# A change to a kernel

A Trainium2 kernel in raw Bass. Each change is traced through the code before it is run; then its result is given, and at the end why.

## The inputs

From the reference program:

~~~python
D_MODEL = 1024
BATCH = 1
SEQ = 256
DEPTH = 1
D_MIX = D_MODEL
MLSTM_WIDTH = D_MIX // 2
MLSTM_HEADS = 4
MLSTM_HEAD_DIM = MLSTM_WIDTH // MLSTM_HEADS
MLSTM_CHUNK = 64
CONV_WIDTH = 4
POOL_WIDTH = D_MIX - MLSTM_WIDTH
POOL_WINDOWS = (2, 4, 8, 16)
POOL_GROUPS = len(POOL_WINDOWS)
POOL_GROUP_DIM = POOL_WIDTH // POOL_GROUPS
N_IN = 4 * MLSTM_WIDTH + 2 * MLSTM_HEADS + POOL_WIDTH
N_EXPERTS = 32
TOP_K = 4
D_FF = D_MODEL
SWIGLU_LIMIT = 7.0
SWIGLU_ALPHA = 1.702
EXPERT_BLOCK = 128
EPS = 1e-5
FOX_HEADS = 8
FOX_HEAD_DIM = 128
FOX_WIDTH = FOX_HEADS * FOX_HEAD_DIM
FOX_BLOCK = 128
GDN_HEADS = 8
GDN_HEAD_K = 128
GDN_HEAD_V = 128
GDN_K_WIDTH = GDN_HEADS * GDN_HEAD_K
GDN_V_WIDTH = GDN_HEADS * GDN_HEAD_V
GDN_CONV = 4
GDN_CONV_CH = 2 * GDN_K_WIDTH + GDN_V_WIDTH
GDN_CHUNK = 64
D_FF_2 = 2816
FFN_CONV = 3
EPS_2 = 1e-6
D_IN = sum(IN_SIZES)
_drawn_inputs = setup_inputs
def setup_inputs(seed=0):
    out = dict(first_inputs(seed))
    for name, value in second_inputs(seed + 1).items():
        if name != "x":
            out[name + "_2"] = value
    return out
def setup_inputs(seed=0):
    import zlib
    import numpy as np
    out = dict(_drawn_inputs(seed))
    spreads = {}
    factors = {'ig_b': 64.0, 'b_gate': 8.0, 'b_up': 8.0, 'b_down': 8.0, 'gdn_norm_2': 3.723}
    for name, (base, spread) in spreads.items():
        noise = np.random.default_rng([zlib.crc32(name.encode()), seed]).standard_normal(out[name].shape)
        drawn = base * np.exp(spread * noise) if base else spread * noise
        out[name] = __import__('jax').numpy.asarray(drawn.astype(out[name].dtype))
    for name, factor in factors.items():
        out[name] = (out[name] * factor).astype(out[name].dtype)
    return out
~~~

## The kernel

This version passes the check below. Parts that the changes do not touch are left out, as marked.

~~~python
from contextlib import ExitStack
import numpy as np
import concourse.bass as bass
from concourse import mybir
F32 = mybir.dt.float32
F32R = mybir.dt.float32r
I32 = mybir.dt.int32
U32 = mybir.dt.uint32
ALU = mybir.AluOpType
ACT = mybir.ActivationFunctionType
AX = mybir.AxisListType
P = 128
D = 1024
S = 256
NT = S // P
KC = D // P
SLOTS = 6
PIECE = 4096
# ... lines 19 to 24 left out
class Ring:
    def __init__(self, sem, tag, buf, first=0, slots=SLOTS):
        self.buf, self.slots = buf, slots
        self.loaded = [sem(f"{tag}_loaded{s}") for s in range(slots)]
        self.first = first
# ... lines 30 to 32 left out
    def slot(self, g):
        s = g % self.slots
        return self.buf[0][:, s, :] if s < 2 else self.buf[1][:, s - 2, :]
    def load(self, eng, g, dst, src):
        eng.dma_start(dst, src).then_inc(self.loaded[g % self.slots], 16)
    def landed(self, pe, g):
        pe.wait_ge(self.loaded[g % self.slots], 16 * (self.nth(g) + 1))
class Banks:
    def __init__(self, sem, tag, ps):
        self.ps = ps
        self.full = [sem(f"{tag}_full{b}") for b in range(8)]
        self.free = [sem(f"{tag}_free{b}") for b in range(8)]
        self.uses = [0] * 8
        self.at = {}
        self.turn = 0
    def plan(self, *keys):
        for key in keys:
            b = self.turn % 8
            self.turn += 1
            self.at[key] = (b, self.uses[b])
            self.uses[b] += 1
    def claim(self, pe, key):
        b, n = self.at[key]
        if n > 0:
            pe.wait_ge(self.free[b], n)
        return self.ps[:, b, :]
    def filled(self, last, key):
        last.then_inc(self.full[self.at[key][0]], 1)
    def take(self, eng, key):
        b, n = self.at[key]
        eng.wait_ge(self.full[b], n + 1)
        return self.ps[:, b, :]
    def release(self, last, key):
        last.then_inc(self.free[self.at[key][0]], 1)
    def moved(self, eng, key):
        b, n = self.at[key]
        eng.wait_ge(self.free[b], n + 1)
    def done(self, eng, key):
# ... lines 71 to 78 stand in the diff
        for q, key in enumerate(keys):
            self.units.append((g, kind, q, key))
    def raw(self, u):
        g, kind, q, _ = self.units[u]
        p = self.ring.slot(g)
        if kind == "columns":
            return p.rearrange("p (c n) -> p c n", c=KC)[:, :, q * P:(q + 1) * P]
        if kind == "up":
            return p.rearrange("p (c h n) -> p c h n", c=KC, h=2)[:, :, q // 2, (q % 2) * P:(q % 2 + 1) * P]
        return p[:, q * D:(q + 1) * D].rearrange("p (c n) -> p c n", c=KC)
    def buf(self, which, u):
        return which[:, u % self.BUFS, :]
    def unnamed(self, u):
        return sum(self.units[w][3] is None for w in range(u + 1))
# ... lines 93 to 99 stand in the diff
        key = self.units[u][3]
        if key is None:
            last.then_inc(self.sem("unit_used"), 1)
        else:
            self.banks.filled(last, key)
    def ahead(self, eng, who, n):
        for u in range(self.emitted.get(who, 0), min(n + self.BUFS, len(self.units))):
            self.emitted[who] = u + 1
            g, _, q, _ = self.units[u]
            hi = self.buf(self.high, u).rearrange("p (c n) -> p c n", c=KC)
            lo = self.buf(self.low, u).rearrange("p (c n) -> p c n", c=KC)
            if who == "high":
                if u >= self.BUFS:
                    self.used(eng, u - self.BUFS)
# ... lines 114 to 127 stand in the diff
    def __call__(self, ins):
        self.n += 1
        ins.then_inc(self.sem, 1)
        self.wait()
    def mark(self, ins):
        self.n += 1
        ins.then_inc(self.sem, 1)
    def wait(self):
        self.eng.wait_ge(self.sem, self.n)
def keep_busy(pe, bank, ones, n):
    for _ in range(n):
# ... lines 139 to 141 left out
def build(nc, A, out):
    top = ExitStack()
    sems = {}
    def sem(name):
        if name not in sems:
            sems[name] = top.enter_context(nc.semaphore(name))
        return sems[name]
    def sb(name, shape, dt=F32, stack=None):
        return (stack or top).enter_context(nc.sbuf_tensor(name, shape, dt))
    with top:
# ... lines 152 to 157 stand in the diff
        tri = sb("tri", [P, P])
        ones = sb("ones", [P, 2 * P])
        sel = sb("sel", [8, 8, P], F32R)
# ... lines 161 to 163 left out
        prm1 = sb("prm1", [P, P])
        prm2 = sb("prm2", [P, P])
        passes = sb("passes", [1, 2], I32)
# ... lines 167 to 189 stand in the diff
        banksC = Banks(sem, "bankC", ps)
        with ExitStack() as b:
            phase_b(nc, A, sem, lambda n, s, dt=F32: sb(n, s, dt, b), ring, banks, locals())
        ab.close()
        high = sb("high", [P, Units.BUFS, D], F32R)
# ... lines 195 to 201 stand in the diff
            yg = [sb("yg_" + w, [P, KC, S], F32R, ce) for w in ("high", "low")]
            X = sb("X", [P, NT, HG, P], stack=ce)
            fv = sb("fv", [P, NT, 512], stack=ce)
            with ExitStack() as c:
                phase_c(nc, A, sem, lambda n, s, dt=F32: sb(n, s, dt, c), ringC, banksC, k, locals())
            with ExitStack() as e:
                phase_e(nc, A, sem, lambda n, s, dt=F32: sb(n, s, dt, e), ringC, banksC, k, locals())
        with ExitStack() as d:
            phase_d(nc, A, out, sem, lambda n, s, dt=F32: sb(n, s, dt, d), ringC, banksC, k, locals())
P1 = dict(norm1_g=0, norm2_g=8, head_norm_g=16, pool_scale=20, conv_w=24)
P2 = dict(norm_mix_2=0, norm_ffn_2=8, gdn_norm_2=16, gdn_conv_w_2=17)
class Kit:
    def __init__(self, nc, sem, ident, ones, stat, x, xn, hT):
        self.nc, self.sem, self.ident, self.ones, self.stat = nc, sem, ident, ones, stat
        self.x, self.xn, self.hT = x, xn, hT
# ... lines 217 to 235 left out
    def mean(self, v, chain, tag, c, r, eps):
        v.wait_ge(self.sem("norm_squares"), self.squares_by(tag)[0])
        v.tensor_scalar(c, c, 1.0 / D, eps, ALU.mult, ALU.add).then_inc(self.sem("norm_mean"), 1)
        v.wait_ge(self.sem("norm_root"), self.nth(tag))
    def squares(self, act, tag, n, junk, before=None):
# ... lines 241 to 249 left out
    def scale(self, v, chain, tag, n, eps, order=None):
# ... lines 251 to 259 left out
    def row_root(self, act, tag, n, t):
# ... lines 261 to 264 left out
        act.activation(c, r, ACT.Sqrt, bias=c, scale=1.0 / D).then_inc(self.sem("norm_root"), 1)
    def row_half(self, v, tag, n, t, eps):
        c = self.stat[:, 4 * n + t:4 * n + t + 1]
        v.wait_ge(self.sem("norm_squares"), self.half_squares_by(tag)[t])
        v.tensor_scalar(c, c, 1.0 / D, eps, ALU.mult, ALU.add).then_inc(self.sem("norm_mean"), 1)
# ... lines 270 to 275 left out
    def row_scale(self, v, chain, tag, n, t, order=None):
# ... lines 277 to 307 left out
    def evacuate(self, v, banks, tag, g, pairs=range(KC // 2)):
# ... lines 309 to 316 left out
def load_extra(sp, A, ringX, p, e):
    w = A[("w_gate", "w_up")[p // 2]][0]
    ringX.load(sp, p, ringX.slot(p).rearrange("p (c n) -> p c n", c=4),
               w[bass.ds(e, 1), (p % 2) * 512:(p % 2 + 1) * 512, :].rearrange("a (c p) n -> p (a c) n", p=P))
class Pieces:
    SLOTS = 8
    SPARE = 3
    ROUND = 4
# ... lines 325 to 336 stand in the diff
        return n - (sum(q < n for q in self.LATE) if first else self.SPARE)
    def holder(self, m):
        return [n for n in range(m + self.SPARE + 1) if n not in self.LATE][m]
    def at(self, n, first):
        return self.nth(n, first) % self.SLOTS
    def place(self, n, first):
        return self.spare[self.LATE.index(n)] if self.is_spare(n, first) else self.places[self.at(n, first)]
    def arrival(self, n, first):
        return self.spare_loaded if self.is_spare(n, first) else self.loaded[self.at(n, first)]
    def load(self, sp, A, n, e, first=False):
        m, h = n % self.PER // 2, n % 2
        sp.dma_start(self.place(n, first), A[("w_gate", "w_up", "w_down")[m]][0][bass.ds(e, 1), h * 512:(h + 1) * 512, :]
                     .rearrange("a (p c) n -> p (a c n)", p=P)).then_inc(self.arrival(n, first), 16)
    def landed(self, pe, n, rnd):
        first = rnd is None
        s, per_round = self.at(n, first), self.ROUND * self.PER // self.SLOTS
        if self.is_spare(n, first):
            pe.wait_ge(self.spare_loaded, 16 * self.SPARE)
        elif first:
            pe.wait_ge(self.loaded[s], 16 * (self.before[s] + 1 + self.nth(n, first) // self.SLOTS))
        else:
            pe.wait_ge(self.loaded[s], 16 * (self.before[s] + 1 + self.nth(n, first) // self.SLOTS) + 16 * per_round * rnd)
        return self.place(n, first).rearrange("p (c n) -> p c n", c=4)
# ... lines 360 to 366 left out
        bank = banks.take(v, (tag, c // 2))
        v.wait_ge(k.sem(tag + "_high"), c // 2 * 2 + 2)
        last = v.scalar_tensor_tensor(low[:, c, :], bank[:, c % 2 * S:(c % 2 + 1) * S], g[:, c:c + 1],
                                      high[:, c, :].bitcast(F32), ALU.mult, ALU.subtract)
# ... lines 371 to 376 left out
        bank = banks.take(act, (tag, c // 2))
# ... lines 378 to 384 left out
def phase_a(nc, A, sem, sb, ring, banks, k, env):
    x, xn, hT, ident, tri, ustrict, ones, sel = (env[n] for n in "x xn hT ident tri ustrict ones sel".split())
    prow1, prow2, prm1, prm2, slot, iota_cap, passes, f8, e4, iota_e, fold = (
# ... lines 388 to 393 stand in the diff
        return (extra if of is None else of)[:, slot, at:at + n].rearrange("p (%s) -> p %s" % (" ".join(names), " ".join(names)),
                                                   **dict(zip(names, shape)))
    part_sums = sb("part_sums", [P, S])
    qkT = part(0, 0, 8, S)
    rows = part(1, 0, 10, S, of=spare)[0:4]
    pool_w = part(1, 10 * S, 4, P, of=spare)
    wg = part(1, 12 * S, KC, 32, of=spare)
    tcount = part(1, 13 * S, S, of=spare)
    yT = part(0, 0, KC, S, of=spare)
    vext = part(0, KC * S, NT, NH, P + 1, of=spare)
    og = part(1, 12 * S, NT, W)
    pa = part(1, 0, 4, S)
    pb = part(1, 4 * S, 4, S)
    inv = part(1, 8 * S, 4, S)
    uT = yT[:, 0:4, :]
    DT = part(0, 8 * S, NT, NH, S)
    hm = qkT[:, 0:4, :].rearrange("p (t a) (b d) -> p t (a b) d", t=NT, b=2)
    sel_plain = part(1, 0, 8, P)[0:8]
    den = sb("den", [P, NT, NH])
    bst = sb("bst", [P, NT * NH, 6])
    mv = sb("mv", [P, NT * NH, 2])
    rs = sb("rs", [P, NT * NH])
    FX, AB, E, L, LF, B, C, M, NM, EM = range(10)
# ... lines 417 to 425 left out
    cnt = sb("cnt", [1, NE])
    cm = sb("cm", [1, 4])
# ... lines 428 to 437 stand in the diff
        return ring.slot(g).rearrange("p (c n) -> p c n", c=KC)
    with nc.Block() as block:
        @block.sync
        def _(sp):
# ... lines 442 to 454 left out
            for n in range(2):
# ... lines 456 to 459 left out
                if n == 0:
                    sp.dma_start(pool_w[:, :, :], A["pool_w"][0].rearrange("g c d -> c g d")).then_inc(sem("pool_w_in"), 16)
# ... lines 462 to 466 left out
                    sp.dma_start(wr[:, :, :].rearrange("p (k c) n -> p k c n", k=2),
                                 A["w_router"][0].rearrange("(k p c) n -> p k c n", k=2, c=4)).then_inc(sem("wr_in"), 16)
# ... lines 469 to 480 stand in the diff
            act.wait_ge(sem("consts"), 1)
            k.prepare(act)
# ... lines 483 to 509 stand in the diff
                banks.release(last, ("o", t))
            for g in range(4):
# ... lines 512 to 540 left out
        def _(g):
# ... lines 542 to 547 left out
            g.affine_select(out=ident[:, :], in_=ones[:, 0:P], compare_op=ALU.is_equal, fill=0.0, base=0,
                            pattern=[[-1, P]], channel_multiplier=1).then_inc(sem("consts"), 1)
            g.affine_select(out=tri[:, :], in_=ones[:, 0:P], compare_op=ALU.is_ge, fill=0.0, base=0,
                            pattern=[[1, P]], channel_multiplier=-1).then_inc(sem("consts"), 1)
            g.affine_select(out=ustrict[:, :], in_=ones[:, 0:P], compare_op=ALU.is_gt, fill=0.0, base=0,
                            pattern=[[1, P]], channel_multiplier=-1).then_inc(sem("consts"), 1)
            g.affine_select(out=sel_plain, in_=sel_plain, compare_op=ALU.is_equal, fill=0.0, base=0,
                            pattern=[[-1, 8], [0, P]], channel_multiplier=1).then_inc(sem("consts"), 1)
            g.iota(iota_cap[:, :, :], pattern=[[0, 2], [1, CAP]], base=0, channel_multiplier=0,
                   allow_small_or_imprecise_dtypes=True).then_inc(sem("consts"), 1)
            g.iota(iota_e[:, :], pattern=[[1, NE]], base=0, channel_multiplier=0,
                   allow_small_or_imprecise_dtypes=True).then_inc(sem("consts"), 1)
            g.iota(tcount[:, :], pattern=[[1, S]], base=1, channel_multiplier=0,
# ... lines 561 to 566 stand in the diff
                                tri[:, :].unsqueeze(1).to_broadcast([P, NH, P]), ALU.mult)\
                    .then_inc(sem("decay_masked"), 1)
            for j in range(2):
                banks.moved(g, ("u", j))
            g.wait_ge(sem("inv"), 4)
            g.wait_ge(sem("consts"), 8)
# ... lines 573 to 580 left out
            g.tensor_tensor(inv[:, :, :], inv[:, :, :], uT[:, :, :], ALU.subtract).then_inc(sem("pooled"), 1)
        @block.vector
        def _(v):
            chain = Chain(v, sem("dveA"))
            k.scale(v, chain, "n1", 0, EPS1)
            bank = banks.take(v, "prm1")
            last = v.tensor_copy(prm1[:, 0:56], bank[:, 0:56])
# ... lines 588 to 603 stand in the diff
            chain(v.tensor_tensor_scan(rows[:, B, :], ones[0:4, :], rows[:, LF, :], 0.0, ALU.mult, ALU.add))
            last = v.scalar_tensor_tensor(rows[:, C, :], bank[0:4, 0:S], gb[:, 0:1], rows[:, B, :],
                                          ALU.add, ALU.subtract)
            banks.release(last, "gates")
            banks.moved(v, "gates")
            chain(v.tensor_tensor_scan(rows[:, M, :], rows[:, C, :], rows[:, C, :], 0.0, ALU.max, ALU.max))
            v.scalar_tensor_tensor(rows[:, NM, :], rows[:, M, :], -1.0, rows[:, B, :], ALU.mult, ALU.subtract)\
# ... lines 611 to 616 stand in the diff
                        o = (c % 2) * S
                        w = prm1[:, 24 + 8 * (3 - i) + c:25 + 8 * (3 - i) + c]
                        if i == 0:
# ... lines 620 to 625 left out
                    if i < 3:
                        chain.wait()
# ... lines 628 to 632 left out
            for h in range(NH):
                if h % 2 == 0:
                    bank = banks.take(v, ("mb", h // 2))
                for t in range(NT):
                    o = (h % 2) * S
                    last = v.tensor_scalar(DT[:, t, h, t * P:], bank[:, o + t * P:o + S],
# ... lines 639 to 648 stand in the diff
                banks.release(last, ("v", t))
            v.wait_ge(sem("decay_masked"), NT)
            for h in range(NH):
                bank = banks.take(v, ("sc", h))
# ... lines 653 to 658 stand in the diff
                    pair = bank[:, 0:2 * (P + 1)].rearrange("p (h d) -> p h d", h=2)
                    dd = den[:, j, 2 * hp:2 * hp + 2]
                    em = ccol[:, 8 + 4 * j + 2 * hp:8 + 4 * j + 2 * hp + 2].unsqueeze(2)
                    chain(v.scalar_tensor_tensor(dd.unsqueeze(2), pair[:, :, P:P + 1], -1.0, em, ALU.mult, ALU.max))
                    chain(v.tensor_tensor(dd.unsqueeze(2), pair[:, :, P:P + 1], dd.unsqueeze(2), ALU.max))
# ... lines 664 to 672 left out
            chain.wait()
            for n in range(NT * NH):
                chain.mark(v.bn_aggr(mv[:, n, :], bst[:, n, :]))
            chain.wait()
# ... lines 677 to 682 left out
            chain.wait()
# ... lines 684 to 714 left out
            chain.wait()
            for t in range(NT):
                chain.mark(v.max_index(i8[:, t, :], v8[:, t, :], lg[:, t, :]))
            chain.wait()
            chain(v.tensor_copy(f8[:, :, :], i8[:, :, :]))
            v.tensor_scalar(f8[:, :, 7:8], v8[:, :, 0:1], -1.0, None, ALU.mult).then_inc(sem("v8neg"), 1)
            for q in range(TOPK):
# ... lines 722 to 731 left out
                if q < TOPK - 1:
                    chain.wait()
# ... lines 734 to 756 left out
        def _(pe):
# ... lines 758 to 767 left out
            pe.wait_ge(sem("consts"), 4)
# ... lines 769 to 774 left out
            few_columns("gr", wg, "n1")
            banks.moved(pe, "gr")
            pe.wait_ge(sem("fold"), 1)
            bank = banks.claim(pe, "gates")
            for n in range(2):
# ... lines 780 to 804 stand in the diff
            for n, r in enumerate((C, EM)):
                for t in range(NT):
                    o = 8 * n + 4 * t
                    last = pe.transpose(bank[:, o:o + 4], rows[:, r, t * P:(t + 1) * P], ident[0:4, 0:4])
            banks.filled(last, "cols")
            for h in range(NH):
                if h % 2 == 0:
                    bank = banks.claim(pe, ("mb", h // 2))
                last = pe.matmul(bank[:, (h % 2) * S:(h % 2 + 1) * S], sel_plain[0:4, h, :], rows[:, M, :],
# ... lines 814 to 822 stand in the diff
                bank = banks.claim(pe, ("sc", h))
# ... lines 824 to 844 stand in the diff
                banks.moved(pe, ("sc", h))
            for j in range(NT):
                for hp in range(2):
                    bank = banks.claim(pe, ("num", j, hp))
                    for h in (2 * hp, 2 * hp + 1):
                        for i in range(j + 1):
                            o = (h % 2) * (P + 1)
# ... lines 852 to 857 stand in the diff
                outs[n, t] = banks.claim(pe, ("out", n, t))
                for c in range(4, KC):
                    if n == t == 0 and c % 2 == 0:
                        banks.moved(pe, ("pool", c // 2 - 2))
                    pe.matmul(outs[n, t], yT[:, c, t * P:(t + 1) * P], piece(OUT0 + n)[:, c, :],
# ... lines 863 to 914 left out
            gather_rows(pe, banks.ps[:, ROWS_BANK, :], env["pick"], xn).then_inc(banks.full[ROWS_BANK], 1)
# ... lines 916 to 922 left out
def phase_b(nc, A, sem, sb, ring, banks, env):
    x, xn, ident, ones, prm1, slot, gate, iota_cap, passes, btab, f8, e4, iota_e, fold = (
        env[n] for n in "x xn ident ones prm1 slot gate iota_cap passes btab f8 e4 iota_e fold".split())
# ... lines 926 to 928 left out
    pieces = env["pieces"]
# ... lines 930 to 943 left out
    first = list(banks.uses)
    def bank_claim(pe, use, i):
        b, nth = use
        pe.wait_ge(banks.free[b], first[b] + uses[b] * i + nth)
        return banks.ps[:, b, :]
    def bank_take(eng, use, i):
        b, nth = use
        eng.wait_ge(banks.full[b], first[b] + uses[b] * i + nth + 1)
        return banks.ps[:, b, :]
    def bank_moved(eng, use, i):
        b, nth = use
        eng.wait_ge(banks.free[b], first[b] + uses[b] * i + nth + 1)
    def bank_done(eng, use, n):
        b, nth = use
        eng.wait_ge(banks.full[b], first[b] + uses[b] * (n - 1) + nth + 1)
    def bank_full(last, use):
        last.then_inc(banks.full[use[0]], 1)
    def bank_free(last, use):
        last.then_inc(banks.free[use[0]], 1)
    def total(t, h):
        return banks.ps[:, SUM + 2 * t + h, :]
    def passes_of(eng):
        eng.wait_ge(sem("passes"), 2)
        return eng.value_load(passes[0:1, 0:1], min_val=1, max_val=S // CAP)
    with nc.Block() as block:
        @block.sync
        def _(sp):
# ... lines 971 to 1000 left out
        def _(v):
# ... lines 1002 to 1007 left out
            v.tensor_scalar(hot[:, 0, :], ones[0:96, 0:CAP], fold[0:96, 0:1], None, ALU.mult).then_inc(sem("hot"), 1)
# ... lines 1009 to 1014 left out
            def weights(q):
# ... lines 1016 to 1018 left out
                chain.wait()
# ... lines 1020 to 1027 left out
            def picks(e, p):
                for t in range(NT):
                    v.tensor_scalar(pick[:, t, :], iota_cap[:, 0, :], slot[:, t, bass.ds(e, 1)],
                                    pass0[:, bass.ds(p, 1)], ALU.subtract, ALU.is_equal).then_inc(sem("picks"), 1)
# ... lines 1032 to 1070 left out
                    v.tensor_tensor(x[:, t, c], total(t, h), env["gain"][:, c], ALU.mult).then_inc(sem("gained"), 1)
# ... lines 1072 to 1087 left out
        def _(act):
# ... lines 1089 to 1118 left out
        def _(pe):
# ... lines 1120 to 1142 left out
            pe.wait_ge(sem("btab_in"), 48)
# ... lines 1144 to 1201 left out
HG = 4
# ... lines 1203 to 1222 left out
def plan_units(units):
    g = 0
    def piece(kind, keys):
        nonlocal g
        units.plan(g, kind, keys)
        g += 1
# ... lines 1229 to 1250 left out
def columns(pe, units, banks, u, keys, xh, xl, before=None):
# ... lines 1252 to 1261 left out
def rows(pe, units, banks, u, keys, xh, xl, before=None):
    bank = [banks.claim(pe, key) for key in keys]
    for q in range(4):
# ... lines 1265 to 1267 left out
        for t in range(NT):
            for c in range(2):
# ... lines 1270 to 1272 left out
                kc = 2 * q + c
# ... lines 1274 to 1281 left out
        bank = banks.claim(pe, keys[t])
        a = slice(t * P, (t + 1) * P)
        for kc in range(KC):
# ... lines 1285 to 1305 left out
def phase_c(nc, A, sem, sb, ring, banks, k, env):
    x, xn, hT, ident, tri, ones, sel, prm2, units, hTh, hTl, yf, yg, prm1, prow1, prow2, stat = (
        env[n] for n in "x xn hT ident tri ones sel prm2 units hTh hTl yf yg prm1 prow1 prow2 stat".split())
# ... lines 1309 to 1321 left out
    X, fv = env["X"], env["fv"]
# ... lines 1323 to 1369 left out
    with nc.Block() as block:
        @block.sync
        def _(sp):
# ... lines 1373 to 1387 left out
        def _(act):
            chain = Chain(act, sem("actC"))
            def ahead(n):
                units.ahead(act, "high", n)
# ... lines 1392 to 1395 left out
            act.copy(wg2_high, wg2).then_inc(sem("wg2_high"), 1)
# ... lines 1397 to 1400 left out
            def gate_rows():
# ... lines 1402 to 1417 left out
                act.copy(row_high[:, GC:BETA + 1, :], rowp[:, :, :]).then_inc(sem("row_high"), 1)
                act.copy(row_high[:, NEGC, :], temp[:, TB, :]).then_inc(sem("row_high"), 1)
# ... lines 1420 to 1425 left out
            for hg in range(2):
                u0 = UNITS_GROUP * hg
                for w in range(3):
                    if hg and w == 1:
                        delta_high(0)
                    for j in range(2):
# ... lines 1432 to 1437 left out
                        part = gT[:, w, 2 * j:2 * j + 2, :]
                        act.activation(part, part, ACT.Silu).then_inc(sem("g_silu"), 1)
# ... lines 1440 to 1529 left out
        def _(g):
            chain = Chain(g, sem("poolC"))
            g.wait_ge(sem("norm_scaled"), k.scaled("nm") + NT)
            units.ahead(g, "low1", -2)
            g.memset(X[:, :, :, :], 0.0).then_inc(sem("wg2_zeroed"), 1)
            chain(g.memset(eps2[:, :], EPS2))
# ... lines 1536 to 1542 stand in the diff
                m = P // (2 * b)
                chain(g.memset(odd, -1.0))
                chain(g.affine_select(out=odd, in_=odd, compare_op=ALU.is_ge, fill=0.0, base=0,
# ... lines 1546 to 1554 left out
            chain.wait()
# ... lines 1556 to 1579 left out
        def _(v):
# ... lines 1581 to 1586 left out
            v.tensor_scalar(c1, c1, 1.0 / D, EPS1, ALU.mult, ALU.add).then_inc(sem("norm_mean"), 1)
            units.ahead(v, "low0", 0)
            v.wait_ge(sem("wg2_high"), 1)
            v.tensor_tensor(wg2_low, wg2, wg2_high.bitcast(F32), ALU.subtract).then_inc(sem("wg2_low"), 1)
# ... lines 1591 to 1618 left out
            def conv(w, name, hg, halves=(0, 1)):
                for j in halves:
                    units.ahead(v, "low0", UNITS_GROUP * hg + 4 * w + 2 * j + 2)
                    bank = banks.take(v, (name, hg, j))
                    for i in range(4):
# ... lines 1624 to 1634 left out
                        if i < 3:
                            chain.wait()
# ... lines 1637 to 1645 left out
            for hg in range(2):
# ... lines 1647 to 1652 left out
                if hg == 0:
                    v.wait_ge(sem("row_high"), 2)
                    v.tensor_tensor(row_low[:, GC:BETA + 1, :], rowp[:, :, :], row_high[:, GC:BETA + 1, :].bitcast(F32),
                                    ALU.subtract).then_inc(sem("row_low"), 1)
                    v.tensor_tensor(row_low[:, NEGC, :], temp[:, TB, :], row_high[:, NEGC, :].bitcast(F32),
                                    ALU.subtract).then_inc(sem("row_low"), 1)
# ... lines 1659 to 1672 left out
                for j in range(4):
                    v.wait_ge(sem("ss_root"), 4 * hg + j + 1)
                    part = gT[:, j // 2, 2 * (j % 2):2 * (j % 2) + 2, :].rearrange("p h s -> p (h s)")
# ... lines 1676 to 1756 left out
        def _(pe):
# ... lines 1758 to 1939 left out
def phase_e(nc, A, sem, sb, ring, banks, k, env):
    x, hT, ident, ones, prm2, prow1, prow2, units, hTh, hTl, yf, yg = (
        env[n] for n in "x hT ident ones prm2 prow1 prow2 units hTh hTl yf yg".split())
# ... lines 1943 to 1945 left out
    part = sb("part", [P, 2, 512])
# ... lines 1947 to 1953 left out
    with nc.Block() as block:
        @block.sync
        def _(sp):
# ... lines 1957 to 1963 left out
        def _(act):
# ... lines 1965 to 1994 left out
        def _(g):
            units.ahead(g, "low1", 4 * UP0 + 3)
        @block.vector
        def _(v):
            def ahead(n):
                units.ahead(v, "low0", n)
# ... lines 2001 to 2037 left out
        def _(pe):
# ... lines 2039 to 2059 left out
def phase_d(nc, A, out, sem, sb, ring, banks, k, env):
    x, xn, hT, ident, prm2, prow1, prow2, units, hTh, hTl = (
        env[n] for n in "x xn hT ident prm2 prow1 prow2 units hTh hTl".split())
# ... lines 2063 to 2066 left out
    gain = sb("gain_final", [P, D])
# ... lines 2068 to 2073 left out
    with nc.Block() as block:
        @block.sync
        def _(sp):
# ... lines 2077 to 2092 left out
        def _(act):
# ... lines 2094 to 2112 left out
        def _(g):
# ... lines 2114 to 2121 left out
        def _(v):
# ... lines 2123 to 2168 left out
        def _(pe):
# ... lines 2170 to 2202 left out
def kernel(**inputs):
# ... lines 2204 to 2206 left out
    arrays, A = {}, {}
    for name in INS:
        a = np.ascontiguousarray(inputs[name])
        arrays[f"in_{name}"] = a
        A[name] = nc.dram_tensor(f"in_{name}", a.shape, mybir.dt.from_np(a.dtype), kind="ExternalInput").ap()
# ... lines 2212 to 2215 left out
~~~

## The check

Each version is built for the chip and then run in the instruction-level simulator with its race detector on. The run must end, and the outputs must be finite and agree with the reference within bounds. A version can fail by a data race, a semaphore race, a deadlock, NaN or inf, wrong values, a read of memory that it has not written, or a refusal by the build. The simulator fills memory that was never written with NaN and refuses most reads of bytes that still belong to an earlier tile. The race detector takes semaphore waits and drains, with what follows from them, as order. Queue order serves between TensorE's matmuls and transposes, except in the row-tile case below; on another engine it does not order a compute instruction's write after an earlier compute instruction's read, whatever the distance. It also counts as data races, when nothing orders them, two engines on one PSUM bank and 32-partition quadrant, reads included; two matmuls from different row tiles of one tiling mode into one bank and quadrant; and two Pool instructions in which different Q7 cores both read or both write the same 16 partitions, the cores being counted from each operand's start partition. A wait on an engine's compute instruction covers its earlier compute instructions. Most reads of SBUF or PSUM bytes last written under another tensor's name are refused, padding included.

## Change 1, to the kernel above

~~~diff
--- before.py
+++ after.py
@@ -71,8 +71,10 @@
         self.take(eng, key)
 class Units:
     BUFS = 4
-    def __init__(self, sem, ring, banks, high, low):
+    def __init__(self, sem, ring, banks, high, low, splits):
         self.sem, self.ring, self.banks, self.high, self.low = sem, ring, banks, high, low
+        self.before = {who: len(splits.at[who]) for who in splits.at}
+        self.used_before = splits.unnamed(len(splits.units) - 1)
         self.units = []
         self.emitted = {}
     def plan(self, g, kind, keys):
@@ -93,7 +95,7 @@
     def used(self, eng, u):
         key = self.units[u][3]
         if key is None:
-            eng.wait_ge(self.sem("unit_used"), self.unnamed(u))
+            eng.wait_ge(self.sem("unit_used"), self.used_before + self.unnamed(u))
         else:
             self.banks.done(eng, key)
     def finish(self, last, u):
@@ -114,14 +116,69 @@
                 eng.wait_ge(self.ring.loaded[g % self.ring.slots], landed_c(g))
                 eng.copy(hi, self.raw(u)).then_inc(self.sem("high_split"), 1)
             elif who == ("low0", "low1")[u % 2]:
-                eng.wait_ge(self.sem("high_split"), u + 1)
+                eng.wait_ge(self.sem("high_split"), self.before["high"] + u + 1)
                 eng.tensor_tensor(lo, self.raw(u), hi.bitcast(F32), ALU.subtract).then_inc(self.sem(who + "_split"), 1)
     def ready(self, pe, u):
-        pe.wait_ge(self.sem("low%d_split" % (u % 2)), u // 2 + 1)
+        pe.wait_ge(self.sem("low%d_split" % (u % 2)), self.before["low%d" % (u % 2)] + u // 2 + 1)
     def freed(self, sp, g):
         for who in (0, 1):
             n = sum(w[0] <= g for w in self.units[who::2])
-            sp.wait_ge(self.sem("low%d_split" % who), n)
+            sp.wait_ge(self.sem("low%d_split" % who), self.before["low%d" % who] + n)
+class Splits:
+    BUFS = 3
+    BY_ONE = 12
+    def __init__(self, sem, ring, banks, high, low):
+        self.sem, self.ring, self.banks, self.high, self.low = sem, ring, banks, high, low
+        self.units = []
+        self.at = {"high": {}, "low0": {}, "low1": {}}
+        self.emitted = {}
+    def plan(self, g, kind, keys):
+        for q, key in enumerate(keys):
+            self.units.append((g, kind, q, key))
+    def raw(self, u):
+        g, kind, q, _ = self.units[u]
+        p = self.ring.slot(g)
+        if kind == "columns":
+            return p.rearrange("p (c n) -> p c n", c=KC)[:, :, q * P:(q + 1) * P]
+        return p[:, q * D:(q + 1) * D].rearrange("p (c n) -> p c n", c=2)
+    def part(self, which, u):
+        return which[:, u % self.BUFS, :].rearrange("p (c n) -> p c n", c=KC if self.units[u][1] == "columns" else 2)
+    def hi(self, u):
+        return self.part(self.high, u)
+    def lo(self, u):
+        return self.part(self.low, u)
+    def maker(self, u):
+        return "low1" if u < self.BY_ONE and u % 2 == 0 else "low0"
+    def unnamed(self, u):
+        return sum(self.units[w][3] is None for w in range(u + 1))
+    def made(self, who, what, ins):
+        self.at[who][what] = len(self.at[who]) + 1
+        ins.then_inc(self.sem(who + "_split"), 1)
+    def wait(self, eng, who, what):
+        eng.wait_ge(self.sem(who + "_split"), self.at[who][what])
+    def ahead(self, eng, who, n):
+        for u in range(self.emitted.get(who, 0), min(n, len(self.units))):
+            self.emitted[who] = u + 1
+            if who == "high":
+                if u >= self.BUFS:
+                    key = self.units[u - self.BUFS][3]
+                    if key is None:
+                        eng.wait_ge(self.sem("unit_used"), self.unnamed(u - self.BUFS))
+                    else:
+                        self.banks.done(eng, key)
+                self.ring.landed(eng, self.units[u][0])
+                self.made("high", u, eng.copy(self.hi(u), self.raw(u)))
+            elif who == self.maker(u):
+                self.wait(eng, "high", u)
+                self.made(who, u, eng.tensor_tensor(self.lo(u), self.raw(u), self.hi(u).bitcast(F32), ALU.subtract))
+    def ready(self, pe, u):
+        self.wait(pe, self.maker(u), u)
+    def finish(self, last, u):
+        key = self.units[u][3]
+        if key is None:
+            last.then_inc(self.sem("unit_used"), 1)
+        else:
+            self.banks.filled(last, key)
 class Chain:
     def __init__(self, eng, sem, n=0):
         self.eng, self.sem, self.n = eng, sem, n
@@ -152,6 +209,8 @@
         ps = top.enter_context(nc.psum_tensor("ps", [P, 8, 512], F32))
         ring01 = sb("ring01", [P, 2, PIECE])
         x = sb("x", [P, NT, D])
+        with ExitStack() as first:
+            hTl_first = sb("hTl_first", [P, KC, S], F32R, first)
         xn = sb("xn", [P, NT, D])
         hT = sb("hT", [P, KC, S])
         ident = sb("ident", [P, P])
@@ -167,23 +226,31 @@
         g2 = sb("g2", [P, KC])
         ab = top.enter_context(ExitStack())
         ring25 = sb("ring25", [P, 4, PIECE], stack=ab)
+        with ExitStack() as first:
+            sb("qk_first", [P, 8, S], stack=first)
+            hTh_first = sb("hTh_first", [P, KC, S], F32R, first)
         extra = sb("extra", [P, 2, PIECE], stack=ab)
-        spare = sb("spare", [P, Pieces.SPARE, PIECE], stack=ab)
+        spare = sb("spare", [P, 2, PIECE], stack=ab)
+        with ExitStack() as first:
+            high_first = sb("high_first", [P, Splits.BUFS, D], F32R, first)
+            low_first = sb("low_first", [P, Splits.BUFS, D], F32R, first)
+        last_spare = sb("last_spare", [P, PIECE], stack=ab)
+        btab = sb("btab", [96, D], stack=ab)
+        gain = sb("gain", [P, D], stack=ab)
         f8 = sb("f8", [P, NT, 8], stack=ab)
         pick = sb("pick", [P, NT, CAP], stack=ab)
         e4 = sb("e4", [P, NT, TOPK], stack=ab)
         iota_e = sb("iota_e", [P, NE], stack=ab)
-        btab = sb("btab", [96, D], stack=ab)
         ustrict = sb("ustrict", [P, P], stack=ab)
         slot = sb("slot", [P, NT, NE], stack=ab)
         gate = sb("gate", [P, NT, NE], stack=ab)
         iota_cap = sb("iota_cap", [P, 2, CAP], stack=ab)
-        gain = sb("gain", [P, D], stack=ab)
         fold = sb("fold", [P, 32], stack=ab)
         ring = Ring(sem, "ringA", (ring01, ring25), first=5)
-        pieces = Pieces(sem, ring, extra, spare)
+        pieces = Pieces(sem, ring, extra, spare, last_spare)
         banks = Banks(sem, "bankA", ps)
         k = Kit(nc, sem, ident, ones, stat, x, xn, hT)
+        splits = Splits(sem, ring, banks, high_first, low_first)
         with ExitStack() as a:
             phase_a(nc, A, sem, lambda n, s, dt=F32: sb(n, s, dt, a), ring, banks, k, locals())
         ringC = Ring(sem, "ringC", (ring01,), slots=2)
@@ -195,7 +262,7 @@
         low = sb("low", [P, Units.BUFS, D], F32R)
         hTh = sb("hTh", [P, KC, S], F32R)
         hTl = sb("hTl", [P, KC, S], F32R)
-        units = Units(sem, ringC, banksC, high, low)
+        units = Units(sem, ringC, banksC, high, low, splits)
         plan_units(units)
         with ExitStack() as ce:
             yf = [sb("yf_" + w, [P, KC, S], F32R, ce) for w in ("high", "low")]
@@ -325,12 +392,12 @@
     PER = 6
     PEEL = 4
     LATE = (47, 71, 95)
-    def __init__(self, sem, ring, extra, spare):
+    def __init__(self, sem, ring, extra, spare, last_spare):
         self.loaded = ring.loaded + [sem("extra_loaded%d" % s) for s in range(2)]
         self.spare_loaded = sem("spare_loaded")
         self.before = [ring.nth(EXPERT + s) for s in range(SLOTS)] + [0, 0]
         self.places = [ring.slot(EXPERT + s) for s in range(SLOTS)] + [extra[:, s, :] for s in range(2)]
-        self.spare = [spare[:, s, :] for s in range(self.SPARE)]
+        self.spare = [spare[:, 0, :], spare[:, 1, :], last_spare[:, :]]
     def is_spare(self, n, first):
         return first and n in self.LATE
     def nth(self, n, first):
@@ -388,6 +455,7 @@
         env[n] for n in "prow1 prow2 prm1 prm2 slot iota_cap passes f8 e4 iota_e fold".split())
     pieces, extra, spare = env["pieces"], env["extra"], env["spare"]
     W = NH * P
+    hTh, hTl = env["hTh_first"], env["hTl_first"]
     def part(slot, at, *shape, of=None):
         n = int(np.prod(shape))
         names = "abc"[:len(shape)]
@@ -428,10 +496,17 @@
     w_in, w_out = A["w_in"][0], A["w_out"][0]
     IN_COLS = [0, W, 2 * W, 4 * W + 2 * NH, 3 * W]
     Q_, K_, V_, U_, O_, OUT0, OUT1 = range(5, 12)
+    splits = env["splits"]
+    for g, name in ((Q_, "qk"), (K_, "qk"), (V_, "v"), (U_, "u"), (O_, "o")):
+        if name in ("v", "o"):
+            splits.plan(g, "rows", (None, None, None, (name, 1)))
+        else:
+            n = 2 * (g == K_)
+            splits.plan(g, "columns", (None, (name, n), None, (name, n + 1)))
     banks.plan("prm1", *[("n1", j) for j in range(4)], "gr", "gates", *[("qk", j) for j in range(4)],
                "cols", ("mb", 0), ("mb", 1), ("v", 0), ("v", 1), *[("sc", h) for h in range(NH)],
-               ("u", 0), ("u", 1), ("o", 0), ("o", 1), ("pool", 0), ("pool", 1),
-               *[("num", j, hp) for j in range(NT) for hp in range(2)],
+               ("u", 0), ("u", 1), ("o", 0), ("o", 1), *[("num", j, hp) for j in range(NT) for hp in range(2)],
+               ("pool", 0), ("pool", 1),
                ("out", 0, 0), ("out", 0, 1), ("out", 1, 0), ("ym", 0), ("ym", 1), ("out", 1, 1), "prm2",
                *[("n2", j) for j in range(4)], "lg", "lgt", "rk")
     def piece(g):
@@ -469,12 +544,12 @@
                     sp.dma_start(brt[:, :], A["b_router"].to_broadcast([P, NE])).then_inc(sem("wr_in"), 16)
             sp.dma_start(env["g2"][:, :].rearrange("p (k c) -> p k c", k=2),
                          A["norm2_g"][0].rearrange("(k p c) -> p k c", k=2, c=4)).then_inc(sem("g2_in"), 16)
-            for m, name in enumerate(("b_gate", "b_up", "b_down")):
-                sp.dma_start(env["btab"][32 * m:32 * m + 32, :], A[name][0]).then_inc(sem("btab_in"), 16)
-            pieces.load(sp, A, Pieces.LATE[2], Pieces.LATE[2] // 6, True)
-            for n, use in ((0, ("qk", 3)), (1, ("v", 1)), (2, ("u", 1)), (3, ("o", 1)), (Pieces.LATE[1], ("pool", 1)),
+            for n, use in ((0, ("qk", 3)), (1, ("v", 1)), (2, ("u", 1)), (3, ("o", 1)), (Pieces.LATE[2], ("o", 1)), (Pieces.LATE[1], ("pool", 1)),
                            (6, ("ym", 1)), (7, ("ym", 1)), (4, ("out", 0, 1)), (5, ("out", 1, 1)), (Pieces.LATE[0], ("out", 1, 1))):
                 banks.done(sp, use)
+                if n == Pieces.LATE[2]:
+                    for m, name in enumerate(("b_gate", "b_up", "b_down")):
+                        sp.dma_start(env["btab"][32 * m:32 * m + 32, :], A[name][0]).then_inc(sem("btab_in"), 16)
                 pieces.load(sp, A, n, n // 6, True)
         @block.scalar
         def _(act):
@@ -483,27 +558,37 @@
             act.wait_ge(sem("x_in"), 16)
             k.squares(act, "n1", 0, hT[:, :, :].rearrange("p (t c) n -> p t (c n)", t=NT))
             k.root(act, "n1", 0)
+            splits.ahead(act, "high", 1)
+            for j in range(4):
+                banks.moved(act, ("n1", j))
+                splits.made("high", ("hT", j), act.copy(hTh[:, 2 * j:2 * j + 2, :], hT[:, 2 * j:2 * j + 2, :]))
             bank = banks.take(act, "gr")
             banks.release(act.copy(part_sums[:, :], bank[:, 0:S]), "gr")
+            splits.ahead(act, "high", 3)
             chain = Chain(act, sem("actA"))
             act.wait_ge(sem("fx"), 1)
             chain(act.activation(rows[:, AB, :], rows[:, FX, :], ACT.Abs))
             chain(act.activation(rows[:, E, :], rows[:, AB, :], ACT.Exp, scale=-1.0))
+            splits.ahead(act, "high", 4)
             act.activation(rows[:, L, :], rows[:, E, :], ACT.Ln, bias=1.0).then_inc(sem("ln1p"), 1)
             act.wait_ge(sem("nm"), 1)
             act.activation(rows[:, EM, :], rows[:, NM, :], ACT.Exp).then_inc(sem("em"), 1)
             for j in range(4):
+                splits.ahead(act, "high", 5 + 2 * j)
                 banks.moved(act, ("qk", j))
                 act.activation(qkT[:, 2 * j:2 * j + 2, :], qkT[:, 2 * j:2 * j + 2, :], ACT.Silu)\
                     .then_inc(sem("qk_silu"), 1)
+            splits.ahead(act, "high", 12)
             banks.moved(act, ("mb", 0))
             banks.moved(act, ("mb", 1))
             for t in range(NT):
                 act.activation(DT[:, t, :, t * P:], DT[:, t, :, t * P:], ACT.Exp).then_inc(sem("decay"), 1)
             for j in range(2):
+                splits.ahead(act, "high", 15 + 2 * j)
                 bank = banks.take(act, ("u", j))
                 last = act.copy(uT[:, 2 * j:2 * j + 2, :], bank.rearrange("p (c t) -> p c t", c=2))
                 banks.release(last, ("u", j))
+            splits.ahead(act, "high", 20)
             for t in range(NT):
                 bank = banks.take(act, ("o", t))
                 last = act.activation(og[:, t, :], bank, ACT.Sigmoid)
@@ -561,6 +646,7 @@
                    allow_small_or_imprecise_dtypes=True).then_inc(sem("consts"), 1)
             g.wait_ge(sem("consts"), 7)
             g.tensor_copy(sel[:, :, :], sel_plain).then_inc(sem("consts"), 1)
+            splits.ahead(g, "low1", Splits.BY_ONE)
             for t in range(NT):
                 g.wait_ge(sem("decay"), t + 1)
                 g.tensor_tensor(DT[:, t, :, t * P:t * P + P], DT[:, t, :, t * P:t * P + P],
@@ -588,16 +674,19 @@
             banks.release(last, "prm1")
             banks.moved(v, "prm1")
             k.evacuate(v, banks, "n1", prm1[:, 0:8])
-            v.wait_ge(sem("consts"), 1)
-            v.tensor_reduce(fold[:, :], ident[:, :].rearrange("p (g e) -> p e g", g=4), AX.X, ALU.add)\
-                .then_inc(sem("fold"), 1)
+            for j in range(4):
+                splits.wait(v, "high", ("hT", j))
+                splits.made("low0", ("hT", j), v.tensor_tensor(hTl[:, 2 * j:2 * j + 2, :], hT[:, 2 * j:2 * j + 2, :],
+                                                              hTh[:, 2 * j:2 * j + 2, :].bitcast(F32), ALU.subtract))
+                if j == 0:
+                    v.wait_ge(sem("consts"), 1)
+                    v.tensor_reduce(fold[:, :], ident[:, :].rearrange("p (g e) -> p e g", g=4), AX.X, ALU.add)\
+                        .then_inc(sem("fold"), 1)
+            splits.ahead(v, "low0", 2)
             v.wait_ge(sem("gb_in"), 32)
             bank = banks.take(v, "gates")
             v.tensor_scalar(rows[:, FX, :], bank[0:4, S:2 * S], gb[:, 1:2], None, ALU.add).then_inc(sem("fx"), 1)
-            v.wait_ge(sem("consts"), 7)
-            chain(v.reciprocal(tcount[:, :], tcount[:, :]))
-            for n in range(4):
-                v.tensor_scalar(inv[:, n, :], tcount[:, :], 1.0 / (2 << n), None, ALU.max).then_inc(sem("inv"), 1)
+            splits.ahead(v, "low0", 4)
             v.wait_ge(sem("ln1p"), 1)
             chain(v.scalar_tensor_tensor(rows[:, LF, :], rows[:, FX, :], 0.0, rows[:, L, :], ALU.min, ALU.subtract))
             v.wait_ge(sem("consts"), 6)
@@ -611,6 +700,7 @@
                 .then_inc(sem("nm"), 1)
             v.tensor_scalar(rows[:, M, :], rows[:, M, :], -1.0, None, ALU.mult).then_inc(sem("negm"), 1)
             for j in range(4):
+                splits.ahead(v, "low0", 4 + 2 * j)
                 bank = banks.take(v, ("qk", j))
                 for i in range(4):
                     for c in (2 * j, 2 * j + 1):
@@ -639,10 +729,16 @@
                                            ccol[:, 4 * t + h:4 * t + h + 1], 0.0, ALU.add, ALU.min)
                 if h % 2:
                     banks.release(last, ("mb", h // 2))
+            splits.ahead(v, "low0", 12)
             for j in (2, 3):
                 v.wait_ge(sem("qk_silu"), j + 1)
                 v.tensor_scalar(qkT[:, 2 * j:2 * j + 2, :], qkT[:, 2 * j:2 * j + 2, :], float(P) ** -0.5, None,
                                 ALU.mult).then_inc(sem("k_scaled"), 1)
+            splits.ahead(v, "low0", 14)
+            v.wait_ge(sem("consts"), 7)
+            chain(v.reciprocal(tcount[:, :], tcount[:, :]))
+            for n in range(4):
+                v.tensor_scalar(inv[:, n, :], tcount[:, :], 1.0 / (2 << n), None, ALU.max).then_inc(sem("inv"), 1)
             for t in range(NT):
                 bank = banks.take(v, ("v", t))
                 last = v.tensor_copy(vext[:, t, :, 0:P], bank.rearrange("p (h d) -> p h d", h=NH))
@@ -653,6 +749,7 @@
                 v.tensor_tensor(DT[:, 0, h, :], bank[:, 0:S], DT[:, 0, h, :], ALU.mult)
                 last = v.tensor_tensor(DT[:, 1, h, P:], bank[:, S:S + P], DT[:, 1, h, P:], ALU.mult)
                 banks.release(last, ("sc", h))
+            splits.ahead(v, "low0", 20)
             for j in range(NT):
                 for hp in range(2):
                     bank = banks.take(v, ("num", j, hp))
@@ -780,25 +877,36 @@
                 last = pe.matmul(bank[0:4, n * S:(n + 1) * S], fold[:, 4 * n:4 * n + 4], part_sums[:, :],
                                  start=True, stop=True)
             banks.filled(last, "gates")
-            def feature_major(g, key, m):
+            def passes3(out, a, b, start, stop):
+                (ah, al), (bh, bl) = a, b
+                pe.matmul(out, ah, bh, start=start, stop=False)
+                pe.matmul(out, ah, bl, start=False, stop=False)
+                return pe.matmul(out, al, bh, start=False, stop=stop)
+            def feature_major(u, key):
                 bank = banks.claim(pe, key)
                 for i in range(2):
+                    splits.ready(pe, u + i)
                     for c in range(KC):
-                        last = pe.matmul(bank[:, i * S:(i + 1) * S], piece(g)[:, c, (m + i) * P:(m + i + 1) * P],
-                                         hT[:, c, :], start=c == 0, stop=c == KC - 1)
-                banks.filled(last, key)
-                return last
-            def token_major(g, key, t):
-                bank = banks.claim(pe, key)
-                for c in range(KC):
-                    last = pe.matmul(bank, hT[:, c, t * P:(t + 1) * P], piece(g)[:, c, :],
-                                     start=c == 0, stop=c == KC - 1)
-                banks.filled(last, key)
-                return last
-            for g in (Q_, K_):
-                ring.landed(pe, g)
-                for m in (0, 2):
-                    last = feature_major(g, ("qk", 2 * (g - Q_) + m // 2), m)
+                        if u == i == 0 and c % 2 == 0:
+                            splits.wait(pe, "low0", ("hT", c // 2))
+                        last = passes3(bank[:, i * S:(i + 1) * S], (splits.hi(u + i)[:, c, :], splits.lo(u + i)[:, c, :]),
+                                       (hTh[:, c, :], hTl[:, c, :]), c == 0, c == KC - 1)
+                    splits.finish(last, u + i)
+            def token_major(u, name):
+                pair = [banks.claim(pe, (name, t)) for t in range(NT)]
+                for q in range(4):
+                    splits.ready(pe, u + q)
+                    for t in range(NT):
+                        a = slice(t * P, (t + 1) * P)
+                        for c in range(2):
+                            kc = 2 * q + c
+                            last = passes3(pair[t], (hTh[:, kc, a], hTl[:, kc, a]),
+                                           (splits.hi(u + q)[:, c, :], splits.lo(u + q)[:, c, :]), kc == 0, kc == KC - 1)
+                        if q == 3 and t == 0:
+                            banks.filled(last, (name, 0))
+                    splits.finish(last, u + q)
+            for j in range(4):
+                feature_major(2 * j, ("qk", j))
             pe.wait_ge(sem("em"), 1)
             pe.wait_ge(sem("negm"), 1)
             bank = banks.claim(pe, "cols")
@@ -814,9 +922,7 @@
                                  start=True, stop=True)
                 if h % 2:
                     banks.filled(last, ("mb", h // 2))
-            ring.landed(pe, V_)
-            for t in range(NT):
-                last = token_major(V_, ("v", t), t)
+            token_major(8, "v")
             pe.wait_ge(sem("qk_silu"), 4)
             pe.wait_ge(sem("k_scaled"), 2)
             for h in range(NH):
@@ -824,21 +930,9 @@
                 pe.matmul(bank[:, 0:S], qkT[:, 4 + h, 0:P], qkT[:, h, :], start=True, stop=True)
                 last = pe.matmul(bank[:, S:S + P], qkT[:, 4 + h, P:S], qkT[:, h, P:S], start=True, stop=True)
                 banks.filled(last, ("sc", h))
-            ring.landed(pe, U_)
-            for m in (0, 2):
-                last = feature_major(U_, ("u", m // 2), m)
-            ring.landed(pe, O_)
-            for t in range(NT):
-                last = token_major(O_, ("o", t), t)
-            pe.wait_ge(sem("pool_w_in"), 16)
-            pe.wait_ge(sem("pooled"), 1)
-            for g in range(4):
-                if g % 2 == 0:
-                    bank = banks.claim(pe, ("pool", g // 2))
-                last = pe.matmul(bank[:, (g % 2) * S:(g % 2 + 1) * S], pool_w[:, g, :], inv[:, g, :],
-                                 start=True, stop=True)
-                if g % 2:
-                    banks.filled(last, ("pool", g // 2))
+            for j in range(2):
+                feature_major(12 + 2 * j, ("u", j))
+            token_major(16, "o")
             for t in range(NT):
                 banks.moved(pe, ("v", t))
             for h in range(NH):
@@ -852,6 +946,15 @@
                             last = pe.matmul(bank[:, o:o + P + 1], DT[:, i, h, j * P:(j + 1) * P], vext[:, i, h, :],
                                              start=i == 0, stop=i == j)
                     banks.filled(last, ("num", j, hp))
+            pe.wait_ge(sem("pool_w_in"), 16)
+            pe.wait_ge(sem("pooled"), 1)
+            for g in range(4):
+                if g % 2 == 0:
+                    bank = banks.claim(pe, ("pool", g // 2))
+                last = pe.matmul(bank[:, (g % 2) * S:(g % 2 + 1) * S], pool_w[:, g, :], inv[:, g, :],
+                                 start=True, stop=True)
+                if g % 2:
+                    banks.filled(last, ("pool", g // 2))
             outs = {}
             def pooled_half(n, t):
                 ring.landed(pe, OUT0 + n)
@@ -1536,7 +1639,7 @@
             chain(g.memset(lm[:, :, :], 0.0))
             for l in range(LEVELS):
                 if l == 3:
-                    g.wait_ge(sem("low0_split"), 1)
+                    g.wait_ge(sem("low0_split"), units.before["low0"] + 1)
                     units.ahead(g, "low1", 0)
                 b = 1 << l
                 odd = lm[:, l, :].rearrange("p (m o r) -> p m o r", o=2, r=b)[:, :, 1, :]
~~~

### Trace

1. Hunks in diff order.
- `Units`: takes `splits`; offsets are added to the waits on `high_split`, `low0_split`, `low1_split` and `unit_used`.
- New `Splits`: three rotating high/low buffers; Act makes highs, Pool the even lows below unit 12, Vector the rest.
- `build`: `hTl_first` is allocated and freed before `xn`; `qk_first` and `hTh_first` before `extra`; `high_first` and `low_first` before `last_spare`, `btab`, `gain`. `spare` shrinks to 2 slots.
- `Pieces`: the third spare place becomes `last_spare`.
- `phase_a` setup: `hTh`, `hTl`; 20 units planned; the pool banks move after the num banks.
- Sync: the `btab` and `LATE[2]` loads move behind `("o", 1)`.
- Act, Pool, Vector: `ahead` calls, `hT` splits, and the `inv` block moved later.
- PE: three-pass matmuls for qk, v, u, o; the pool matmuls follow num.
- `phase_c`: the `low0_split` wait gets an offset.

2. Unit counts. Q_ and K_ give units 0 to 7, V_ 8 to 11, U_ 12 to 15, O_ 16 to 19. The PE calls `feature_major(2 * j, ...)` for j=0..3, `token_major(8, "v")`, `feature_major(12 + 2 * j, ...)`, `token_major(16, "o")`. These agree. `finish` on unit 1 fills `("qk", 0)`, on unit 11 `("v", 1)`; `("v", 0)` is filled separately at q=3, t=0. Each bank is filled once.

3. Does a high copy overwrite a buffer still in use? Unit 3 reuses buffer 0. Act waits for `unit_used` >= 1, since unit 0 has key None. Unit 4 waits for `banks.done(eng, ("qk", 0))`, the last matmul of unit 1. Unit 11 waits on unit 8, key None. The low maker waits for the new high copy, so its write follows the same PE reads. PE completion also implies that the old low had been made, because `ready` waited for it. The rotation closes.

4. Where do the new buffers lie? `high_first` takes 3*1024*4 = 12288 B and `low_first` the same, 24576 B in all. `last_spare` 16384 + `btab` 4096 + `gain` 4096 = 24576 B. The loads of `btab` and `LATE[2]` wait for `banks.done(sp, ("o", 1))`, which is the finish of unit 19, the last reader. `gain`'s load is in left-out lines. The printed loads close.

5. `hTl_first` is 8*256*4 = 8192 B, as is `xn`. Vector writes `hTl` after `k.evacuate(v, banks, "n1", ...)`, which takes the four n1 banks; their fills follow the transposes that read `xn`. The body of `evacuate` is left out, but Vector also waits `splits.wait(v, "high", ("hT", j))`, and Act had waited `banks.moved(act, ("n1", j))`. Those banks are released only after the PE filled them, and for j=0 a question remains: is the transpose of pair 3 done when pair 0's `hTl` is written? Vector's evacuation of all four pairs precedes in program order, and its takes wait for full. That closes it.

6. `hTh_first`. `qk_first` [P, 8, S] takes 8192 B from the point where `ring25` ends, and `hTh_first` takes the next 8192 B. Both are closed and `extra` [P, 2, 4096] starts at that same point. So `hTh_first` covers bytes 8192 to 16384 of `extra`, the upper half of slot 0. `qkT = part(0, 0, 8, S)` is the lower half, so it is clear. Who else uses the upper half? `DT = part(0, 8 * S, NT, NH, S)`: `of` is None, so it is `extra[:, 0, 2048:4096]`, in bytes 8192 to 16384. The line is unchanged. `DT[:, t, h, :]` lies exactly on `hTh[:, 4 * t + h, :]`.

7. Is `hTh` dead by the time `DT` is written? PE order: qk units 0 to 7, `cols`, `("mb", 0)`, `("mb", 1)`, then `token_major(8, "v")`, the sc matmuls, `feature_major(12 ...)` and `token_major(16, "o")`. The v, u and o matmuls all read `hTh`. Vector order: conv j=0..3, then the loop `last = v.tensor_scalar(DT[:, t, h, t * P:], bank[...]` gated by `banks.take(v, ("mb", h // 2))`. That wait covers PE instructions only through the mb fills, which stand before the v matmuls. No printed wait holds Vector for v, u or o.

8. Order in the other direction, for each q of the v group. q=0 waits `splits.ready(pe, 8)`: maker is `low1` on Pool, whose source Act copies in `ahead(act, "high", 9)`, before the third Silu. q=1 waits for unit 9, made by Vector in `splits.ahead(v, "low0", 10)` at j=3, before the conv of j=3 and before any `DT` write. q=2 waits for unit 10 on Pool, from Act's `ahead(..., 11)`, before Act waits for mb. `claim` of `("v", 0)` waits for bank 6, freed by gates; `("v", 1)` waits for bank 7, freed by `("qk", 0)`. None follows a `DT` write. So for q=0, t=0 the PE reads `hTh[:, 0, 0:128]` while Vector writes `DT[:, 0, 0, 0:256]` over the same bytes, with neither ordered before the other. The same holds for kc=1 and for kc 2 and 3 against `DT[:, 0, 2..3]`.

9. Does q=3 escape? Unit 11 is odd, so Vector makes it, in `splits.ahead(v, "low0", 12)`, which stands after the `DT` loop. The PE's wait on it places its reads of `hTh` kc 6 and 7 after the writes of `DT[:, 1, 2..3, 128:]`. For t=1 these are the same bytes, last written under `extra`'s name: a refused read and wrong data on every schedule. Act's Exp of `DT` has also begun by then. Both faults stem from the one overlap.

10. Which is met first? The PE can run q=0 to q=2 as soon as units 8 to 10 are ready, while Vector still has the conv of j=3 with four taps for two chunks. The first `DT` write then comes after unordered PE reads, and before unit 11's low exists, so before the certain refused read. If the PE were late instead, its q=0 read would meet foreign bytes and the race together. The race is present on every schedule.

11. Remaining places. The bank order for num and pool agrees between `banks.plan` and the PE. The moved `inv` block stands on Vector before the v evacuation, and Pool waits `sem("inv")` >= 4 after its decay work, which needs Act's Exp and, through it, Vector's `mb` releases, and these stand earlier on Vector, as the `inv` block stands before its wait for `decay_masked`; no cycle. The `Units` offsets equal the totals left by `Splits`: high 20 + 4, low1 6, low0 14 + 4, `unit_used` 14. The keys per group are (None, key, None, key) for qk, 4 Nones in all, and (None, None, None, key) for v, u and o, 9 more, which gives 13, not 14; that total is computed by `splits.unnamed`, from the same list as `finish`, so the code stays consistent.

12. Correction to step 11: BY_ONE is 12, so low1 makes units 0, 2, .., 10, six units, and low0 the other 14; that part stands.

13. Forecast: Vector's writes of `DT` over `hTh_first` are unordered with the PE's reads for the v projection, and the race should be reported first. The refused read at q=3 behind it is the next candidate.

Verdict before the run: it fails with a data race (chance of passing: 4 in 100).

### Result

The version failed with a data race.

~~~text
RaceCondition: Single-core race (core 0)
WRITE(extra) without proper synchronization with prior op READ(hTh_first) which is PE instruction #244, but this WRITE is only synchronized with PE instructions through #240.
Prior Instruction I-899 :  PE Matmult out=[dt.float32@ps_set+3072:[[4096, 128], [1, 512]]] in=[dt.float32r@low_first_set+2048:[[3072, 128], [1, 512]], dt.float32r@hTh_first_set:[[2048, 128], [1, 128]]] start_tensor_calc=False stop_tensor_calc=False tile_size=(128, 128) tile_position=(0, 0) 
Current Instruction I-408 : DVE TensorScalarPtr wait:S[bankA_full4]>=2 out=[dt.float32@extra_set+2048:[[8192, 128], [1, 256]]] in=[dt.float32@ps_set+2048:[[4096, 128], [1, 256]], dt.float32@ccol_set:[[16, 128], [1, 1]], 0] op0=AluOpType.add reverse0=False op1=AluOpType.min reverse1=False apply_transpose=False is_tensor_scalar_addr=False is_scalar_tensor_tensor=False is_tensor_tensor_scan=False negate_second_output=False 
~~~

## Trying a fix

Steps 6 to 8 found this: DVE I-408 writes `DT` at `extra_set+2048` with PE known through #240, while I-899, PE #244, reads `hTh_first` for v. `DT` needs 8S bytes clear of `hTh`: `yT`'s, once `uT` moves to the dead `rows` FX to L.

~~~diff
--- before.py
+++ after.py
@@ -474,6 +474,6 @@
     pb = part(1, 4 * S, 4, S)
     inv = part(1, 8 * S, 4, S)
-    uT = yT[:, 0:4, :]
-    DT = part(0, 8 * S, NT, NH, S)
+    uT = part(1, 0, 4, S, of=spare)
+    DT = part(0, 0, NT, NH, S, of=spare)
     hm = qkT[:, 0:4, :].rearrange("p (t a) (b d) -> p t (a b) d", t=NT, b=2)
     sel_plain = part(1, 0, 8, P)[0:8]
~~~

`DT` then fills `spare` slot 0 up to 8S, where `vext` starts. Pool and `ym` results likely reach `yT` only after bank fills that follow the num matmuls, `DT`'s last readers. `uT` covers only FX, AB, E and L, dead before `nm`; the `LATE[1]` load follows `pooled`. The remaining risk is left-out code that uses `DT` as scratch after num or fills `yT` early, or a second fault in the new split sequence. Chance of passing: 77 in 100.

The patched version passed the check.

The patched version passed in the simulator, with no chip run. It cures the fault: `hTh_first` no longer shares bytes with `DT`, and no wait or part of the change is lost. The forecast guessed, marked likely, at the left-out writers of `yT`; the run met no fault there. One slip stands: "8S bytes" should be 8S elements, 8192 bytes per partition. The two moves were tested only together.

## Why change 1 failed

The rule that decides the case comes from the check: a write needs an order, by semaphore waits or drains, after another engine's earlier read of the same bytes, under whatever tensor name they were read. A chip would be harmed too, since its engines run unsynchronised, and the Vector-made low of unit 11 even puts the PE's last v reads after the overwrite. Before the change the v projection read `hT`, a separate buffer, so the same `DT` lines were safe.

The trace in hindsight. The forecast of a data race was right, and steps 6 to 8 decide the case. Step 11 is false in "(None, None, None, key) for v, u and o, 9 more" and "13, not 14": `u` is planned as columns, so the Nones are 2+2+3+2+3 = 12, and "`unit_used` 14" in the same step is false too. Step 9 is false in "Act's Exp of `DT` has also begun by then": Act waits for the `("mb", 1)` release, but nothing orders Exp before the PE's unit 11 reads. The refused read of step 9 was never reached by a run; the patched version takes away its overlap as well. Steps 4 and 5 lean on left-out `gain` and `evacuate` lines.

To carry over. When a temporary tensor is allocated and freed under a later buffer, list every view carved from that buffer by byte range. For each view that shares bytes with the temporary and is written after it, find the order that puts the view's writes after the temporary's last read, including reads by projections issued later.
